# A change to a kernel

A Trainium2 kernel in raw Bass. Each change is traced through the code before it is run; then its result is given, and at the end why.

## The inputs

From the reference program:

~~~python
D_MODEL = 1024
BATCH = 1
SEQ = 256
DEPTH = 1
SSD_INNER = D_MODEL
SSD_HEAD_DIM = 64
SSD_HEADS = SSD_INNER // SSD_HEAD_DIM
SSD_GROUPS = 4
SSD_STATE = 128
SSD_CHUNK = 128
SSD_CONV = 4
SSD_BC = SSD_GROUPS * SSD_STATE
SSD_CONV_CH = SSD_INNER + 2 * SSD_BC
DT_MIN = 0.001
DT_MAX = 0.1
ATT_HEAD_DIM = 64
ATT_HEADS = D_MODEL // 128
ATT_INNER = ATT_HEADS * ATT_HEAD_DIM
Q_BLOCK = 128
N_GROUPS = 4
EXPERTS_PER_GROUP = 4
N_EXPERTS = N_GROUPS * EXPERTS_PER_GROUP
TOP_K = 2
EXPERT_FF = D_MODEL // 2
IN_SIZES = (SSD_INNER, SSD_CONV_CH, SSD_HEADS, ATT_INNER, ATT_INNER, ATT_INNER, ATT_HEADS, D_MODEL, D_MODEL)
N_IN = sum(IN_SIZES)
N_MOD = 6
DEEPNORM_ALPHA = (2 * DEPTH) ** 0.25
DEEPNORM_BETA = (8 * DEPTH) ** -0.25
LN_EPS = 1e-5
DEPTH_2 = 2
HEAD_DIM = 64
ROPE_THETA = 10000.0
NORM_EPS = 1e-6
QUERY_BLOCK = 128
N_MEM = 256
SWA_HEADS = 8
SWA_KV_HEADS = 2
SWA_WINDOW = 128
NSA_HEADS = 8
NSA_KV_GROUPS = 2
NSA_CMP_BLOCK = 32
NSA_CMP_STRIDE = 16
NSA_SEL_BLOCK = 64
def setup_inputs(seed=0):
    out = dict(first_inputs(seed))
    for name, value in second_inputs(seed + 1).items():
        if name != "x":
            out[name + "_2"] = value
    return out
def setup_inputs(seed=0):
    import zlib
    import numpy as np
    out = dict(_drawn_inputs(seed))
    spreads = {}
    factors = {'b_mod': 3.553,
     'conv_b': 5.441,
     'd_skip': 3.688,
     'ssd_norm_w': 4.55,
     'b_router_group': 6.046,
     'b_router_expert': 8.0,
     'swa_sinks_2': 3.651,
     'nsa_pe_k_2': 8.0,
     'mla_q_norm_2': 3.851,
     'norm_xattn_2': 3.464}
    for name, (base, spread) in spreads.items():
        noise = np.random.default_rng([zlib.crc32(name.encode()), seed]).standard_normal(out[name].shape)
        drawn = base * np.exp(spread * noise) if base else spread * noise
        out[name] = jnp.asarray(drawn.astype(out[name].dtype))
    for name, factor in factors.items():
        out[name] = (out[name] * factor).astype(out[name].dtype)
    return out
~~~

## The kernel

This version passes the check below. Parts that the changes do not touch are left out, as marked.

~~~python
from contextlib import ExitStack
import numpy as np
import concourse.bass as bass
from concourse import mybir
F32 = mybir.dt.float32
F32R = mybir.dt.float32r
I32 = mybir.dt.int32
ALU = mybir.AluOpType
ACT = mybir.ActivationFunctionType
AX_X = mybir.AxisListType.X
P = 128
SEQ = 256
TB = SEQ // P
D = 1024
KD = D // P
HALF = 512
# ... lines 17 to 19 left out
SSD_HEADS, SSD_P, SSD_GROUPS, SSD_N = 16, 64, 4, 128
SSD_R = SSD_HEADS // SSD_GROUPS
CONV_TILES = (D + 2 * SSD_GROUPS * SSD_N) // P
CONV_K = 4
FOX_HEADS = 8
# ... lines 25 to 35 left out
LAYERS = 2
HEADS, HD = 8, 64
# ... lines 38 to 40 left out
MLA_Q, MLA_KV, MLA_QK, MLA_ROPE = 384, 256, 96, 32
XH, XD = 4, 128
# ... lines 43 to 49 left out
SLOTS = 3
SLOT = KD * HALF
# ... lines 52 to 54 left out
    def __init__(self, ap, full, free, given=0):
        self.ap, self.full, self.free, self.given = ap, full, free, given
        self.start, self.per, self.uses, self.total = {}, {}, {}, given
    def begin(self, part, per_round):
        self.part, self.start[part], self.per[part], self.uses[part] = part, self.total, per_round, []
    def turn(self, name, rnd=0):
# ... lines 61 to 68 left out
    def nth(self, part, name, rnd=0):
        return self.start[part] + rnd * self.per[part] + self.uses[part].index(name) + 1
class Steps:
    def __init__(self, eng, sem):
        self.eng, self.sem, self.base, self.n, self.rnd, self.per = eng, sem, 0, 0, 0, 0
    def begin(self, rnd, per):
        self.n, self.rnd, self.per = 0, rnd, per
    def done(self, ins):
        ins.then_inc(self.sem, 1)
        self.n += 1
    def settle(self):
        self.eng.wait_ge(self.sem, self.base + self.rnd * self.per + self.n)
# ... lines 81 to 83 left out
        self.n, self.rnd, self.per = 0, 0, 0
class Named:
    def __init__(self, sem, **parts):
        self.sem, self.parts, self.start, total = sem, {}, {}, 0
        for part, (rounds, names) in parts.items():
            self.parts[part], self.start[part] = names, total
            total += rounds * len(names)
        self.total = total
    def at(self, part, name, rnd=0):
        names = self.parts[part]
        return self.start[part] + rnd * len(names) + names.index(name) + 1
# ... lines 95 to 102 stand in the diff
                + ["bra", "brb", "brc", "memk", "out0", "out1", "memv", "xq", "xo"]
                + [f"gu{i}" for i in range(KFF // 2)] + [f"fd{i}" for i in range(6)])
# ... lines 105 to 107 left out
SEL_STEPS = [("sel", pp, qb) for pp in range(2) for qb in range(TB)]
WIN_STEPS = [("win", pp, qb) for pp in range(2) for qb in range(TB)]
# ... lines 110 to 116 stand in the diff
    if name.startswith("in"):
        return KD * (IN_AT[int(name[2:]) + 1] - IN_AT[int(name[2:])])
    return (KFF % KF) * D if name == "fd5" else SLOT
# ... lines 120 to 132 left out
    place, at, landed = {}, 0, [0] * SLOTS
    for part, (rounds, names) in PARTS.items():
        per = [0] * SLOTS
# ... lines 136 to 145 left out
PLACE = place_chunks()
LAYER_USES = {"G0": 34, "G1": 34, "S": 27, "P": 27, "O": 44, "X": 28}
LAYER_DVE_STEPS = 132
def two_blocks(nc, t, out):
    with ExitStack() as ctx, nc.allow_non_contiguous_dma(reason="small vectors turned onto partitions"):
        def sb(name, shape, dt=F32):
            return ctx.enter_context(nc.sbuf_tensor(name, shape, dt))
        def sem(name):
            return ctx.enter_context(nc.semaphore(name))
# ... lines 155 to 160 stand in the diff
        ident = sb("ident", [P, P])
# ... lines 162 to 170 left out
        angle = sb("angle", [P, 4, TB, HD // 2])
# ... lines 172 to 177 left out
        bias24 = sb("bias24", [P, SSD_HEADS + FOX_HEADS])
        a_log_b = sb("a_log_b", [P, SSD_HEADS])
        d_skip_b = sb("d_skip_b", [P, SSD_HEADS])
        sp = sb("sp", [P, 6, TB, SSD_HEADS + FOX_HEADS])
        dt_a = sb("dt_a", [P, 5, TB, SSD_HEADS])
# ... lines 183 to 208 left out
        cmp_k = sb("cmp_k", [P, 2 * CMP])
# ... lines 210 to 215 stand in the diff
            assert at + n <= ARENA, (at, shape)
# ... lines 217 to 223 left out
        at = 0
# ... lines 225 to 244 left out
        PAD = SEQ + CONV_K - 1
        BIAS_ROW = P - (len(MOD_CHUNKS) - len(MOD_FIRST)) * (HALF // P)
        xbc_pad = view(at, CONV_TILES, PAD)
# ... lines 248 to 260 left out
        q_t, k_t, v_rows = view(at, 4, SEQ), view(at + 1024, 4, SEQ), view(at + 2048, TB, HALF)
# ... lines 262 to 266 left out
        S_AT = at
# ... lines 268 to 273 left out
        at = 0
# ... lines 275 to 310 left out
        at = S_AT + 3072
# ... lines 312 to 318 left out
        def view_r(name, at, *shape):
            return nc.alloc_sbuf_tensor_at(name, [P, *shape], F32R, offset=arena_at + at * 4)
# ... lines 321 to 326 stand in the diff
        o_high = {"a": view_r("oa_high", ROT_AT + 1024, KF, SEQ), "b": view_r("ob_high", KT_AT, KF, SEQ), "c": view_r("oc_high", KT_AT + 1024, KF, SEQ)}
# ... lines 328 to 335 left out
        S, PT = bank("s", 2, 2), bank("p", 4, 2)
        O, X = bank("o", 6, 1), bank("x", 7, 1)
        G, BANKS = (G0, G1), {"G0": G0, "G1": G1, "S": S, "P": PT, "O": O, "X": X}
# ... lines 339 to 353 left out
        in_c, in_vec = sem("in_c"), sem("in_vec")
# ... lines 355 to 357 left out
        sp_exp, sp_ln, sp_abs, sp_one = sem("sp_exp"), sem("sp_ln"), sem("sp_abs"), sem("sp_one")
        conv_done, conv_tanhed = sem("conv_done"), sem("conv_tanhed")
        angle_ready, sines_ready = sem("angle_ready"), sem("sines_ready")
        sums_exp, forget_ready = sem("sums_exp"), sem("forget_ready")
# ... lines 362 to 370 stand in the diff
        expert_landed = [sem(f"expert_landed_{name}") for name in PAIR_CHUNKS]
# ... lines 372 to 381 left out
        rows = Named(sem("rows_ready"), first=(1, ["h_left", "h_right", "gy", "mg", "h2"]),
# ... lines 383 to 393 left out
        def chunk(eng, part, name, rnd=0):
            slot, count, per = PLACE[part, name]
            eng.wait_ge(landed[slot], count + rnd * per)
            return ring[:, slot, :]
        def keys(w, k, n):
            return w[:, 0:k * n].rearrange("p (k n) -> p k n", n=n)
        block = ctx.enter_context(nc.Block())
        @block.tensor
        def _(pe):
# ... lines 403 to 417 left out
            def turn_rows(tag, pieces, rnd=0, size=P, ready={}):
                for r in range(0, len(pieces), 2):
# ... lines 420 to 423 left out
                    for i, piece in enumerate(pieces[r:r + 2]):
                        for tb in range(TB):
# ... lines 426 to 437 stand in the diff
                for tb in blocks:
                    b = banks_of(part, tag)[tb]
                    claim(b, tag, rnd)
                    both = passes(lhs, w)
                    for k in range(nk):
                        for i, (x, a) in enumerate(both):
                            ins = pe.matmul(b.ap[:, 0:n], x[:, k, tb * P:(tb + 1) * P], a[:, k, lo:lo + n],
                                            start=k == 0 and i == 0, stop=k == nk - 1 and i == len(both) - 1)
                    ins.then_inc(b.full, 1)
                if last:
                    used[part, name] = (b, tag)
            def product_turned(part, name, tag, rhs, w, nk, rnd=0):
                for f in range(4):
                    b = G[f // 2]
                    if f % 2 == 0:
                        claim(b, tag, rnd)
                    for k in range(nk):
                        both = passes(w, rhs)
                        for i, (a, x) in enumerate(both):
                            ins = pe.matmul(b.ap[:, (f % 2) * SEQ:(f % 2 + 1) * SEQ], a[:, k, f * P:(f + 1) * P], x[:, k, :],
                                            start=k == 0 and i == 0, stop=k == nk - 1 and i == len(both) - 1)
                    if f % 2:
                        ins.then_inc(b.full, 1)
                used[part, name] = (G1, tag)
# ... lines 462 to 547 left out
            turn_rows("h", [lambda tb, k=k: h_rows[:, tb, k * P:(k + 1) * P] for k in range(KD)],
                      ready={0: (rows.sem, rows.at("first", "h_left")), 2: (rows.sem, rows.at("first", "h_right"))})
# ... lines 550 to 561 stand in the diff
                pe.wait_ge(b.free, b.nth("first", "v"))
            pe.wait_ge(forget_ready, 1)
# ... lines 564 to 591 left out
            for c in range(TB):
                for g in range(SSD_GROUPS):
                    b = G[g % 2]
                    claim(b, f"seg{c}{g}")
                    for r in range(SSD_R):
                        h = g * SSD_R + r
# ... lines 598 to 604 stand in the diff
            for g in range(SSD_GROUPS):
# ... lines 606 to 612 stand in the diff
# ... lines 613 to 620 left out
# ... lines 621 to 639 stand in the diff
# ... lines 640 to 737 left out
                pe.wait_ge(rows.sem, rows.at("layer", "mix", l))
# ... lines 739 to 746 left out
                pe.wait_ge(rows.sem, rows.at("layer", "lat", l))
# ... lines 748 to 758 left out
                pe.wait_ge(rows.sem, rows.at("layer", "twice", l))
                turn_rows("nsc", [pair(kc_twice, 0, i) for i in range(4)], l)
                pe.wait_ge(rows.sem, rows.at("layer", "swa", l))
# ... lines 762 to 765 left out
                pe.wait_ge(rows.sem, rows.at("layer", "nsa", l))
# ... lines 767 to 772 left out
                pe.wait_ge(rows.sem, rows.at("layer", "blk", l))
# ... lines 774 to 780 left out
                pe.wait_ge(rows.sem, rows.at("layer", "hcv", l))
# ... lines 782 to 800 left out
                    pe.wait_ge(probs.sem, probs.at("layer", tag, l))
# ... lines 802 to 811 left out
                pe.wait_ge(rows.sem, rows.at("layer", "mk", l))
# ... lines 813 to 818 left out
                        pe.wait_ge(rows.sem, rows.at("layer", "ob", l))
# ... lines 820 to 824 left out
                        pe.wait_ge(rows.sem, rows.at("layer", "mem", l))
# ... lines 826 to 829 left out
                pe.wait_ge(rows.sem, rows.at("layer", "merged", l))
# ... lines 831 to 835 left out
                pe.wait_ge(rows.sem, rows.at("layer", "xattn", l))
# ... lines 837 to 846 left out
                pe.wait_ge(rows.sem, rows.at("layer", "ffn", l))
# ... lines 848 to 872 left out
        def _(sync):
# ... lines 874 to 906 left out
            def load(part, name, rnd=0):
# ... lines 908 to 927 left out
                for d, s in zip(dsts, pieces):
                    sync.dma_start(d, s).then_inc(landed[slot], 16)
                last[slot] = (part, name, rnd)
            sync.dma_start(c_col[:, :], t["c"].rearrange("a (p k) -> p (a k)", p=P)).then_inc(in_c, 16)
            for name in FIRST_CHUNKS:
# ... lines 933 to 939 stand in the diff
            def load_pair(p, q):
                for j, name in enumerate(PAIR_CHUNKS):
                    where, count = done_with[name]
# ... lines 943 to 1012 left out
        def _(act):
# ... lines 1014 to 1028 left out
            def copy_turned(part, tag, n, dst, rnd=0, size=P):
                for r in range(n):
                    b = (X, O)[r % 2]
                    d = dst(r)
                    act.wait_ge(b.full, b.nth(part, f"{tag}{r}", rnd))
                    act.activation(d, b.ap[0:size, 0:d.shape[1] * SEQ].rearrange("p (k n) -> p k n", n=SEQ), ACT.Copy).then_inc(b.free, 1)
            def take(part, name, dst, func=ACT.Copy, scale=1.0, rnd=0):
                for i, b in enumerate(banks_of(part, name)):
                    d = dst(i)
                    act.wait_ge(b.full, b.nth(part, name, rnd))
                    src = b.ap[:, 0:d.free_size()]
                    if len(d.shape) == 3:
                        src = src.rearrange("p (a n) -> p a n", n=d.shape[2])
                    act.activation(d, src, func, scale=scale).then_inc(b.free, 1)
# ... lines 1043 to 1050 stand in the diff
                n = chunk_size(name)
                act.activation(high_w[name][:, 0:n], ring[:, slot, 0:n], ACT.Copy).then_inc(high_ready.sem, 1)
# ... lines 1053 to 1073 left out
            def attention(part, steps, rnd=0, filler=None, between={}):
                exp_step(part, steps[0], rnd)
                for n, step in enumerate(steps):
# ... lines 1077 to 1082 left out
                    act.activation(probs_t[:, :, 0:kb, :], PT.ap[:, :].rearrange("p (i b n) -> p i b n", i=4, b=2)[:, :, 0:kb, :], ACT.Copy)\
# ... lines 1084 to 1113 stand in the diff
                b, i = G[tb], int(name[2:])
                act.wait_ge(b.full, b.nth("first", name))
                act.activation(gate_ssd[:, tb, i * HALF:(i + 1) * HALF], b.ap[:, :], ACT.Tanh, scale=0.5).then_inc(b.free, 1)
# ... lines 1117 to 1120 left out
            act.activation(dt_a[:, 4], dt_a[:, 4], ACT.Exp).then_inc(sums_exp, 1)
            act.wait_ge(O.full, O.nth("first", "b_rows"))
            act.activation(b_rows[:, :, :], O.ap[:, :].rearrange("p (g n) -> p g n", n=SSD_N), ACT.Copy).then_inc(O.free, 1)
# ... lines 1124 to 1133 stand in the diff
            copy_turned("first", "mg", 4, lambda r: h_t[:, 2 * r:2 * r + 2, :])
# ... lines 1135 to 1171 left out
                def done(tag):
                    b = banks_of("layer", tag)[1]
                    return b.full, b.nth("layer", tag, l)
                make_high("in1", l, (last_used, l + 1))
                act.wait_ge(x_ready.sem, x_ready.start["layer"] + l)
# ... lines 1177 to 1187 left out
                act.wait_ge(var_ready.sem, var_ready.at("layer", "qn", l))
# ... lines 1189 to 1210 left out
                    act.wait_ge(masked.sem, masked.at("layer", tag, l))
# ... lines 1212 to 1266 left out
        def _(dve):
# ... lines 1268 to 1270 left out
            def across(v, n):
                return v.unsqueeze(1).broadcast_to([v.shape[0], n, v.shape[1]])
# ... lines 1273 to 1278 left out
            def turned_low(tag, tiles, dst, high, rnd, gains=None, whole=None):
                for k in range(tiles):
                    b, i = (X, O)[k // 2 % 2], k % 2
                    if i == 0:
                        dve.wait_ge(x_high.sem, x_high.at("layer", f"{tag}{k // 2}", rnd))
# ... lines 1284 to 1288 left out
                    elif i == 1:
                        ins = dve.tensor_tensor(dst[:, k - 1:k + 1, :], b.ap[:, :].rearrange("p (k n) -> p k n", n=SEQ),
# ... lines 1291 to 1296 stand in the diff
                dve.wait_ge(rstd_ready.sem, rstd_ready.at(part, name, rnd))
# ... lines 1298 to 1392 left out
            def add_modulation(i):
                slot, count, _ = PLACE["first", MOD_CHUNKS[i]]
                w, total = keys(ring[:, slot, :], KD, HALF), mod_cols(i)
                dve.wait_ge(landed[slot], count)
                for k in range(KD):
                    if k == 0:
                        ins = dve.tensor_scalar(total, w[:, k, :], c_act[:, k:k + 1], None, ALU.mult)
                    else:
                        ins = dve.scalar_tensor_tensor(total, w[:, k, :], c_act[:, k:k + 1], total, ALU.mult, ALU.add)
                    if k < KD - 1:
                        st.done(ins)
                        st.settle()
                ins.then_inc(mod_parts, 1)
            def take_modulation(i):
                b = mod_bank(i)
                dve.wait_ge(b.full, b.nth("first", MOD_CHUNKS[i]))
                plus = 0.0 if i // 2 in (0, 3) else 1.0
                dve.tensor_scalar(mod_cols(i), b.ap[:, 0:HALF], plus, None, ALU.add).then_inc(b.free, 1)
# ... lines 1411 to 1416 left out
            for half, name in enumerate(("h_left", "h_right")):
# ... lines 1418 to 1422 left out
                scale_shift(h_rows[:, :, cols], mod[:, 1, cols], mod[:, 0, cols]).then_inc(rows.sem, 1)
            dve.wait_ge(X.full, X.nth("first", "conv_col"))
# ... lines 1425 to 1430 stand in the diff
            st.settle()
            for tb in range(TB):
                st.done(dve.tensor_scalar(angle[:, 2, tb, :], inv_freq[:, :], pos_f[:, tb:tb + 1], None, ALU.mult))
# ... lines 1434 to 1452 left out
            dve.wait_ge(sines_ready, 1)
            hh = HD // 2
            st.done(dve.tensor_copy(rope_c[:, :, 0:hh], angle[:, 1]))
# ... lines 1456 to 1499 stand in the diff
                    for tile in range(4 * c, 4 * c + 4):
# ... lines 1501 to 1511 left out
                ins.then_inc(conv_done, 1)
# ... lines 1513 to 1530 stand in the diff
                    dve.wait_ge(b.full, b.nth("first", f"att{half}"))
# ... lines 1532 to 1559 left out
            for i in range(TB * SSD_GROUPS):
# ... lines 1561 to 1566 stand in the diff
            dve.wait_ge(S.full, S.nth("first", "yo"))
            dve.tensor_tensor(xs[:, 0], S.ap[:, :].rearrange("p (h d) -> p h d", d=SSD_P), over(dt_a[:, 3, 1, :], SSD_P), ALU.mult).then_inc(S.free, 1)
# ... lines 1569 to 1573 left out
# ... lines 1574 to 1579 stand in the diff
                    dve.wait_ge(b.full, b.nth("first", f"so{i}"))
                    dve.scalar_tensor_tensor(gate_ssd[:, tb, cols], gate_ssd[:, tb, cols], 1.0, b.ap[:, :], ALU.add, ALU.mult).then_inc(b.free, 1)
# ... lines 1582 to 1588 stand in the diff
# ... lines 1589 to 1603 left out
# ... lines 1604 to 1609 stand in the diff
            for b in G:
# ... lines 1611 to 1720 left out
# ... lines 1721 to 1731 stand in the diff
                    st.done(dve.tensor_scalar(w2_k[:, i, :], w2[:, 0, :], 0.5, None, ALU.mult))
# ... lines 1733 to 1746 stand in the diff
# ... lines 1747 to 1763 left out
# ... lines 1764 to 1771 stand in the diff
                rope([(by_head(nsa_q[:, tb, :]), by_head(proj[:, tb, C_BQ:C_KC]), tb) for tb in range(TB)]
                     + [(by_head(nsa_k[:, tb, 0:P]), by_head(proj[:, tb, C_KS:C_VS]), tb) for tb in range(TB)]
                     + [(by_head(nsa_k[:, tb, P:]), by_head(proj[:, tb, C_KW:C_VW]), tb) for tb in range(TB)], hh, cos64, sin64).then_inc(rows.sem, 1)
# ... lines 1775 to 1779 left out
                rms_rows("layer", "kvn", MLA_KV, RMS_EPS, lambda tb: proj[:, tb, C_KV:C_KR], lambda tb: lat[:, tb, MLA_Q:], l).then_inc(rows.sem, 1)
# ... lines 1781 to 1787 left out
                dve.wait_ge(rows.sem, rows.at("layer", "nsa", l))
# ... lines 1789 to 1860 left out
                def branch(i):
# ... lines 1862 to 1868 stand in the diff
# ... lines 1869 to 1879 left out
# ... lines 1880 to 1907 stand in the diff
                        x = x_rows[:, tb, half * HALF:(half + 1) * HALF]
# ... lines 1909 to 1915 stand in the diff
                    dve.wait_ge(ff_high_ready, l * (KFF // 2) + c + 1)
                    dve.tensor_tensor(ff_low[:, 2 * c:2 * c + 2, :], v, ff_high[:, 2 * c:2 * c + 2, :].bitcast(F32), ALU.subtract).then_inc(ff_low_ready, 1)
                for c in range(KFF // 2):
                    dve.wait_ge(gate_tanhed, l * (KFF // 2) + c + 1)
                    dve.scalar_tensor_tensor(ff_tmp[:, 2 + c % 2, :], ff_tmp[:, c % 2, :], 1.0, G0.ap[:, :], ALU.add, ALU.mult).then_inc(G0.free, 1)
                    dve.wait_ge(G1.full, G1.nth("layer", f"gu{c}", l))
# ... lines 1922 to 1933 stand in the diff
# ... lines 1934 to 1968 left out
~~~

## The check

Each version is built for the chip and then run in the instruction-level simulator with its race detector on. The run must end, and the outputs must be finite and agree with the reference within bounds. A version can fail by a data race, a semaphore race, a deadlock, NaN or inf, wrong values, a read of memory that it has not written, or a refusal by the build. The simulator fills memory that was never written with NaN and refuses most reads of bytes that still belong to an earlier tile.

## Change 1, to the kernel above

~~~diff
--- before.py
+++ after.py
@@ -95,8 +95,8 @@
 MOD_CHUNKS = [f"mod{i}" for i in range(6 * D // HALF)]
 MOD_FIRST = [MOD_CHUNKS[i] for i in (0, 2, 1, 3)]
 MOD_SUMMED = [0, 2, 8, 9, 10, 11]
-FIRST_CHUNKS = (MOD_FIRST + ["dtf"] + [f"xbc{i}" for i in range(4)] + ["q", "k", "v", "mod8", "z0", "mod9", "z1", "mod10", "ga0", "mod11", "ga1",
-                "gs0", "att", "gs1", "mod4", "so0", "so1", "mod5", "o0", "o1", "mod6", "mod7"])
+FIRST_CHUNKS = (MOD_FIRST + ["dtf"] + [f"xbc{i}" for i in range(4)] + ["q", "k", "v", "z0", "z1", "ga0", "ga1", "mod8", "gs0", "mod9", "att", "gs1",
+                "mod4", "so0", "so1", "mod10", "mod5", "o0", "o1", "mod11", "mod6", "mod7"])
 PAIR_CHUNKS = ["gate0", "up0", "gate1", "up1", "down0", "down1"]
 GATE_CHUNKS = [f"g{i}" for i in range(6)]
 LAYER_CHUNKS = ([f"in{i}" for i in IN_ORDER] + ["g0", "qb", "kvb", "g1", "g2", "cmp", "g3", "g4", "g5"]
@@ -110,7 +110,8 @@
 MLA_STEPS = [("mla", pp, qb) for pp in range(2) for qb in range(TB)]
 X_STEPS = [("x", 0, qb) for qb in range(TB)]
 LAYER_STEPS = SWA_STEPS + CMP_STEPS + SEL_STEPS + WIN_STEPS + MLA_STEPS + X_STEPS
-FILLERS = {("fox", 0, 0): ("gs0", 0), ("swa", 0, 0): "g1", ("sel", 0, 0): "g5"}
+FILLERS = {("fox", 0, 0): ("gs0", 0), ("fox", 0, 1): ("gs0", 1), ("swa", 0, 0): "g1", ("sel", 0, 0): "g5"}
+FIRST_SPLIT = [f"xbc{i}" for i in range(4)] + ["q", "k", "v", "z0", "z1", "ga0", "ga1"]
 SPLIT = [f"in{i}" for i in IN_ORDER] + ["bra", "brb", "brc", "memk", "out0", "out1", "memv", "xq", "xo"] + [f"gu{i}" for i in range(KFF // 2)] + [f"fd{i}" for i in range(6)]
 SPLIT_X = [f"{tag}{i}" for tag, n in (("mix", 4), ("oa", 2), ("ob", 2), ("oc", 2), ("mem", 4), ("mg", 4), ("hx", 4), ("ox", 2), ("hf", 4)) for i in range(n)]
 def chunk_size(name):
@@ -155,6 +156,7 @@
         ring_at = -(-nc.sbuf_base // 32) * 32
         ring = sb("ring", [P, SLOTS, SLOT])
         x_rows = sb("x_rows", [P, TB, D])
+        h_rows_at = -(-nc.sbuf_base // 32) * 32
         h_rows = sb("h_rows", [P, TB, D])
         h_t_at = -(-nc.sbuf_base // 32) * 32
         h_t = sb("h_t", [P, KD, SEQ])
@@ -210,6 +212,7 @@
         arena_at = -(-nc.sbuf_base // 32) * 32
         arena = sb("arena", [P, ARENA])
         ring_r = nc.alloc_sbuf_tensor_at("ring_r", [P, SLOTS, SLOT], F32R, offset=ring_at)
+        first_low = nc.alloc_sbuf_tensor_at("first_low", [P, KD, SEQ], F32R, offset=h_rows_at)
         h_t_r = nc.alloc_sbuf_tensor_at("h_t_r", [P, KD, SEQ], F32R, offset=h_t_at)
         def view(at, *shape):
             n = int(np.prod(shape))
@@ -321,6 +324,9 @@
         early_places = view_r("early_w0", QT_AT + SLOT, SLOT), view_r("early_w1", QT_AT, SLOT)
         late_places = view_r("late_w0", 0, SLOT), view_r("late_w1", LAT_AT, SLOT)
         high_w = {name: (early_places if name.startswith("in") else late_places)[i % 2] for i, name in enumerate(SPLIT)}
+        first_places = view_r("first_w0", S_AT - 2048, SLOT), view_r("first_w1", 0, SLOT)
+        high_w.update({name: first_places[i % 2] for i, name in enumerate(FIRST_SPLIT)})
+        first_high = view_r("first_high", 6 * D + CONV_TILES * SEQ, KD, SEQ)
         mix_high, mix_low = view_r("mix_high", LAT_AT, KD, SEQ), view_r("mix_low", LAT_AT + KD * SEQ, KD, SEQ)
         ROT_AT, KT_AT = QT_AT - 2816, QT_AT + 2048
         o_low = {"a": view_r("oa_low", LAT_AT - 1024, KF, SEQ), "b": view_r("ob_low", SLOT, KF, SEQ), "c": view_r("oc_low", ROT_AT, KF, SEQ)}
@@ -362,9 +368,10 @@
         seg_exp, seg_cut, decay_ready = sem("seg_exp"), sem("seg_cut"), sem("decay_ready")
         conv_ready, xdt_ready = sem("conv_ready"), sem("xdt_ready")
         route_in, route_out = sem("route_in"), sem("route_out")
-        high_ready = Named(sem("high_ready"), layer=(LAYERS, SPLIT))
-        low_ready = Named(sem("low_ready"), layer=(LAYERS, SPLIT))
+        high_ready = Named(sem("high_ready"), first=(1, FIRST_SPLIT), layer=(LAYERS, SPLIT))
+        low_ready = Named(sem("low_ready"), first=(1, FIRST_SPLIT), layer=(LAYERS, SPLIT))
         x_high = Named(sem("x_high"), layer=(LAYERS, SPLIT_X))
+        first_low_ready = sem("first_low_ready")
         ff_high_ready, ff_low_ready = sem("ff_high_ready"), sem("ff_low_ready")
         gate_tanhed, ff_used = sem("gate_tanhed"), sem("ff_used")
         picked_ready, rounds_ready, sums_cleared = sem("picked_ready"), sem("rounds_ready"), sem("sums_cleared")
@@ -426,12 +433,12 @@
                             ins = pe.transpose(b.ap[0:size, i * SEQ + tb * P:i * SEQ + (tb + 1) * P], piece(tb), ident[:, :])
                     ins.then_inc(b.full, 1)
             def weights(part, name, k, n, rnd=0):
-                if part == "layer" and name in SPLIT:
-                    return split_chunk(name, k, n, rnd)
+                if name in (SPLIT if part == "layer" else FIRST_SPLIT):
+                    return split_chunk(name, k, n, rnd, part)
                 return keys(chunk(pe, part, name, rnd), k, n)
-            def split_chunk(name, k, n, rnd):
-                pe.wait_ge(low_ready.sem, low_ready.at("layer", name, rnd))
-                return keys(high_w[name], k, n), keys(ring_r[:, PLACE["layer", name][0], :], k, n)
+            def split_chunk(name, k, n, rnd, part="layer"):
+                pe.wait_ge(low_ready.sem, low_ready.at(part, name, rnd))
+                return keys(high_w[name], k, n), keys(ring_r[:, PLACE[part, name][0], :], k, n)
             def passes(lhs, rhs):
                 return [(lhs[0], rhs[0]), (lhs[0], rhs[1]), (lhs[1], rhs[0])] if isinstance(lhs, tuple) else [(lhs, rhs)]
             def product_rows(part, name, tag, lhs, w, nk, lo, n, rnd=0, last=True, blocks=range(TB)):
@@ -550,12 +557,14 @@
             turned("first", "h", 4)
             w = chunk(pe, "first", "dtf")[:, 0:KD * 24].rearrange("p (k n) -> p k n", n=24)
             product_rows("first", "dtf", "dtf", h_t, w, KD, 0, 24)
-            for name in ["xbc0", "xbc1", "xbc2", "xbc3", "q", "k"]:
-                product_turned("first", name, name, h_t, keys(chunk(pe, "first", name), KD, HALF), KD)
-            for name, i in (("v", None), ("z0", 8), ("z1", 9), ("ga0", 10), ("ga1", 11)):
-                product_rows("first", name, name, h_t, keys(chunk(pe, "first", name), KD, HALF), KD, 0, HALF)
-                if i:
-                    modulation(i)
+            pe.wait_ge(first_low_ready, 1)
+            for name in FIRST_SPLIT:
+                w, x = weights("first", name, KD, HALF), (first_high, first_low)
+                if name in ("v", "z0", "z1", "ga0", "ga1"):
+                    product_rows("first", name, name, x, w, KD, 0, HALF)
+                else:
+                    product_turned("first", name, name, x, w, KD)
+            modulation(8)
             def gate_half(name, tb):
                 product_rows("first", name, name, h_t, keys(chunk(pe, "first", name), KD, HALF), KD, 0, HALF, last=tb == 1, blocks=(tb,))
             for b in G:
@@ -598,7 +607,7 @@
                         ins = pe.matmul(b.ap[:, r * P:(r + 1) * P], dt_a[:, 1, c, h:h + 1].broadcast_to([P, P]), tri[:, 0:P],
                                         start=True, stop=True)
                     ins.then_inc(b.full, 1)
-            gate_half("gs0", 1)
+            gate_half("gs1", 0)
             pe.wait_ge(xdt_ready, 1)
             pe.wait_ge(O.free, O.nth("first", "b_rows"))
             claim(S, "states")
@@ -606,7 +615,8 @@
                 ins = pe.matmul(S.ap[:, g * SEQ:(g + 1) * SEQ], b_rows[:, g, :],
                                 x_end[:, g * SSD_R:(g + 1) * SSD_R, :].rearrange("p h d -> p (h d)"), start=True, stop=True)
             ins.then_inc(S.full, 1)
-            gate_half("gs1", 0)
+            gate_half("gs1", 1)
+            modulation(9)
             for c in range(TB):
                 claim(PT, f"yd{c}")
                 for g in range(SSD_GROUPS):
@@ -621,19 +631,20 @@
             for g in range(SSD_GROUPS):
                 ins = pe.matmul(S.ap[:, g * SEQ:(g + 1) * SEQ], conv[:, 12 + g, P:SEQ], states[:, g, :], start=True, stop=True)
             ins.then_inc(S.full, 1)
-            gate_half("gs1", 1)
             modulation(4)
             pe.wait_ge(rows.sem, rows.at("first", "gy"))
             turn_rows("gy", [lambda tb, k=k: ssd_y[:, tb, k * P:(k + 1) * P] for k in range(KD)])
             turned("first", "gy", 4)
             for name in ["so0", "so1"]:
                 product_rows("first", name, name, y_turned, keys(chunk(pe, "first", name), KD, HALF), KD, 0, HALF)
+            modulation(10)
             modulation(5)
             pe.wait_ge(rows.sem, rows.at("first", "mg"))
             turn_rows("mg", [lambda tb, k=k: gate_att[:, tb, k * P:(k + 1) * P] for k in range(KD)])
             turned("first", "mg", 4)
             for name in ["o0", "o1"]:
                 product_rows("first", name, name, h_t, keys(chunk(pe, "first", name), KD, HALF), KD, 0, HALF)
+            modulation(11)
             modulation(6)
             modulation(7)
             pe.wait_ge(rows.sem, rows.at("first", "h2"))
@@ -933,7 +944,10 @@
                 load("first", name)
             for name, use, rnd in last:
                 where, what = used[name, use]
-                sync.wait_ge(where.full, where.nth(name, what, rnd))
+                if isinstance(where, Bank):
+                    sync.wait_ge(where.full, where.nth(name, what, rnd))
+                else:
+                    sync.wait_ge(where, what(rnd))
             done_with = {"gate0": (expert_used, lambda q: q * 3 + 5), "up0": (M0.full, lambda q: M0.nth("moe", "hidden0", q)),
                          "gate1": (expert_used, lambda q: q * 3 + 6), "up1": (M1.full, lambda q: M1.nth("moe", "hidden1", q)),
                          "down0": (expert_used, lambda q: q * 3 + 7), "down1": (MX.full, lambda q: MX.nth("moe", "out", q))}
@@ -1043,8 +1057,8 @@
             def square_rows(part, name, src, junk, rnd=0):
                 act.activation(junk(0), src(0), ACT.Square, accum_out=square_sum[:, 0:1])
                 act.activation(junk(1), src(1), ACT.Square, accum_out=square_sum[:, 1:2]).then_inc(squares.sem, 1)
-            def make_high(name, rnd, *free):
-                slot, count, per = PLACE["layer", name]
+            def make_high(name, rnd, *free, part="layer"):
+                slot, count, per = PLACE[part, name]
                 act.wait_ge(landed[slot], count + rnd * per)
                 for where, value in free:
                     act.wait_ge(where, value)
@@ -1084,30 +1098,42 @@
                         .then_inc(PT.free, 1)
                     if n in between:
                         between[n]()
-            copy_turned("first", "h", 4, lambda r: h_t[:, 2 * r:2 * r + 2, :])
-            act.wait_ge(angle_ready, 1)
-            act.activation(angle[:, 0:2], angle[:, 0:2], ACT.Sin).then_inc(sines_ready, 1)
+            make_high("xbc0", 0, part="first")
+            for r in range(4):
+                b = (X, O)[r % 2]
+                act.wait_ge(b.full, b.nth("first", f"h{r}"))
+                for dst in (h_t, first_high):
+                    ins = act.activation(dst[:, 2 * r:2 * r + 2, :], b.ap[:, :].rearrange("p (k n) -> p k n", n=SEQ), ACT.Copy)
+                ins.then_inc(b.free, 1)
+            make_high("xbc1", 0, (rows.sem, rows.at("first", "h_right")), part="first")
             def conv_gate(c):
                 act.wait_ge(conv_done, c + 1)
                 act.activation(conv_tanh[:, 4 * c:4 * c + 4, :], conv[:, 4 * c:4 * c + 4, :], ACT.Tanh).then_inc(conv_tanhed, 1)
+            act.wait_ge(sp_abs, 1)
+            act.activation(a_log_b[:, :], a_log_b[:, :], ACT.Exp)
+            act.activation(sp[:, 1], sp[:, 1], ACT.Exp, scale=-1.0).then_inc(sp_exp, 1)
+            act.wait_ge(sp_one, 1)
+            act.activation(sp[:, 3], sp[:, 2], ACT.Ln).then_inc(sp_ln, 1)
+            def take_first(name, *how):
+                take("first", name, *how)
+                if FIRST_SPLIT.index(name) + 2 < len(FIRST_SPLIT):
+                    make_high(FIRST_SPLIT[FIRST_SPLIT.index(name) + 2], 0, part="first")
             for i in range(4):
-                take("first", f"xbc{i}", lambda j, i=i: xbc_pad[:, 4 * i + 2 * j:4 * i + 2 * j + 2, CONV_K - 1:])
+                take_first(f"xbc{i}", lambda j, i=i: xbc_pad[:, 4 * i + 2 * j:4 * i + 2 * j + 2, CONV_K - 1:])
                 if i == 0:
-                    act.wait_ge(sp_abs, 1)
-                    act.activation(a_log_b[:, :], a_log_b[:, :], ACT.Exp)
-                    act.activation(sp[:, 1], sp[:, 1], ACT.Exp, scale=-1.0).then_inc(sp_exp, 1)
-                    act.wait_ge(sp_one, 1)
-                    act.activation(sp[:, 3], sp[:, 2], ACT.Ln).then_inc(sp_ln, 1)
+                    act.wait_ge(angle_ready, 1)
+                    act.activation(angle[:, 0:2], angle[:, 0:2], ACT.Sin).then_inc(sines_ready, 1)
                 else:
                     conv_gate(i - 1)
-            take("first", "q", lambda j: q_t[:, 2 * j:2 * j + 2, :])
+            take_first("q", lambda j: q_t[:, 2 * j:2 * j + 2, :])
             conv_gate(3)
-            take("first", "k", lambda j: k_t[:, 2 * j:2 * j + 2, :])
-            take("first", "v", lambda j: v_rows[:, j, :])
+            take_first("k", lambda j: k_t[:, 2 * j:2 * j + 2, :])
+            take_first("v", lambda j: v_rows[:, j, :])
             for i in range(2):
                 for tb, b in enumerate(G):
                     act.wait_ge(b.full, b.nth("first", f"z{i}"))
                     act.activation(z_silu[:, tb, i * HALF:(i + 1) * HALF], b.ap[:, :], ACT.Tanh, scale=0.5).then_inc(z_tanhed, 1)
+                make_high(f"ga{i}", 0, part="first")
             for i in range(2):
                 take("first", f"ga{i}", lambda tb, i=i: gate_att[:, tb, i * HALF:(i + 1) * HALF], ACT.Tanh, 0.5)
             def take_gate_half(name, tb):
@@ -1124,10 +1150,9 @@
             for i in range(TB * SSD_GROUPS):
                 act.wait_ge(seg_cut, i + 1)
                 act.activation(decay[:, i], decay[:, i], ACT.Exp).then_inc(seg_exp, 1)
-            take_gate_half("gs0", 1)
+            take_gate_half("gs1", 0)
             act.wait_ge(S.full, S.nth("first", "states"))
             act.activation(states[:, :, :], S.ap[:, :].rearrange("p (g n) -> p g n", n=SSD_R * SSD_P), ACT.Copy).then_inc(S.free, 1)
-            take_gate_half("gs1", 0)
             take_gate_half("gs1", 1)
             act.wait_ge(gy_ready, 1)
             square_rows("first", "gy", lambda tb: ssd_y[:, tb, :], lambda tb: z_silu[:, tb, :])
@@ -1291,6 +1316,10 @@
                                                 high[:, k - 1:k + 1, :].bitcast(F32), ALU.subtract)
                     if i == 1:
                         ins.then_inc(b.free, 1)
+            def make_low(name, part="layer", rnd=0):
+                n, slot = chunk_size(name), PLACE[part, name][0]
+                dve.wait_ge(high_ready.sem, high_ready.at(part, name, rnd))
+                dve.tensor_tensor(ring_r[:, slot, 0:n], ring[:, slot, 0:n], high_w[name][:, 0:n].bitcast(F32), ALU.subtract).then_inc(low_ready.sem, 1)
             def rms_rows(part, name, n, eps, src, dst, rnd=0):
                 dve.wait_ge(squares.sem, squares.at(part, name, rnd))
                 dve.tensor_scalar(var_in[:, :], square_sum[:, :], 1.0 / n, eps, ALU.mult, ALU.add).then_inc(var_ready.sem, 1)
@@ -1425,6 +1454,44 @@
             nc_ = CONV_TILES * (CONV_K + 1)
             st.done(dve.tensor_scalar(conv_col[:, 0:nc_], X.ap[:, 0:nc_], 0.5, None, ALU.mult))
             dve.tensor_copy(conv_col[:, nc_:], X.ap[:, nc_:nc_ + KD]).then_inc(X.free, 1)
+            make_low("xbc0", "first")
+            for b, r in ((X, 2), (O, 3)):
+                dve.wait_ge(b.free, b.nth("first", f"h{r}"))
+            dve.tensor_tensor(first_low[:, :, :], h_t[:, :, :], first_high[:, :, :].bitcast(F32), ALU.subtract).then_inc(first_low_ready, 1)
+            for tb, b in enumerate(G):
+                dve.wait_ge(b.full, b.nth("first", "dtf"))
+                dve.tensor_tensor(sp[:, 0, tb, :], b.ap[:, 0:24], bias24[:, :], ALU.add).then_inc(b.free, 1)
+            for b in G:
+                dve.wait_ge(b.free, b.nth("first", "dtf"))
+            st.done(dve.tensor_scalar(sp[:, 0, :, SSD_HEADS:], sp[:, 0, :, SSD_HEADS:], -1.0, None, ALU.mult))
+            st.settle()
+            dve.scalar_tensor_tensor(sp[:, 1], sp[:, 0], -1.0, sp[:, 0], ALU.mult, ALU.max).then_inc(sp_abs, 1)
+            dve.wait_ge(sp_exp, 1)
+            dve.tensor_scalar(sp[:, 2], sp[:, 1], 1.0, None, ALU.add).then_inc(sp_one, 1)
+            dve.wait_ge(sp_one, 1)
+            st.done(dve.tensor_scalar(sp[:, 4], sp[:, 2], -1.0, None, ALU.add))
+            st.settle()
+            st.done(dve.tensor_scalar(sp[:, 5], sp[:, 4], 0.0, None, ALU.is_equal))
+            st.settle()
+            st.done(dve.tensor_tensor(sp[:, 4], sp[:, 4], sp[:, 5], ALU.add))
+            st.settle()
+            st.done(dve.reciprocal(sp[:, 4], sp[:, 4]))
+            st.done(dve.tensor_tensor(sp[:, 5], sp[:, 5], sp[:, 1], ALU.mult))
+            st.settle()
+            st.done(dve.tensor_tensor(sp[:, 4], sp[:, 4], sp[:, 1], ALU.mult))
+            st.settle()
+            dve.wait_ge(sp_ln, 1)
+            st.done(dve.tensor_tensor(sp[:, 3], sp[:, 3], sp[:, 4], ALU.mult))
+            st.settle()
+            st.done(dve.tensor_tensor(sp[:, 3], sp[:, 3], sp[:, 5], ALU.add))
+            st.settle()
+            st.done(dve.scalar_tensor_tensor(sp[:, 5], sp[:, 0], 0.0, sp[:, 3], ALU.max, ALU.add))
+            st.settle()
+            st.done(dve.tensor_copy(dt_a[:, 0], sp[:, 5, :, 0:SSD_HEADS]))
+            st.done(dve.tensor_scalar(sp[:, 5, :, SSD_HEADS:], sp[:, 5, :, SSD_HEADS:], HD ** 0.5, None, ALU.mult))
+            st.settle()
+            dve.scalar_tensor_tensor(dt_a[:, 1], dt_a[:, 0], -1.0, across(a_log_b[:, :], TB), ALU.mult, ALU.mult).then_inc(forget_ready, 1)
+            make_low("xbc1", "first")
             dve.wait_ge(consts, 1)
             dve.wait_ge(in_vec, 16 * 7)
             st.done(dve.tensor_copy(pos_f[:, :], pos_i[:, :]))
@@ -1456,44 +1523,12 @@
             st.done(dve.tensor_copy(rope_c[:, :, hh:], angle[:, 1]))
             st.done(dve.tensor_scalar(rope_s[:, :, 0:hh], angle[:, 0], -1.0, None, ALU.mult))
             st.done(dve.tensor_copy(rope_s[:, :, hh:], angle[:, 0]))
-            for tb, b in enumerate(G):
-                dve.wait_ge(b.full, b.nth("first", "dtf"))
-                dve.tensor_tensor(sp[:, 0, tb, :], b.ap[:, 0:24], bias24[:, :], ALU.add).then_inc(b.free, 1)
-            for b in G:
-                dve.wait_ge(b.free, b.nth("first", "dtf"))
-            st.done(dve.tensor_scalar(sp[:, 0, :, SSD_HEADS:], sp[:, 0, :, SSD_HEADS:], -1.0, None, ALU.mult))
-            st.settle()
-            dve.scalar_tensor_tensor(sp[:, 1], sp[:, 0], -1.0, sp[:, 0], ALU.mult, ALU.max).then_inc(sp_abs, 1)
-            dve.wait_ge(sp_exp, 1)
-            dve.tensor_scalar(sp[:, 2], sp[:, 1], 1.0, None, ALU.add).then_inc(sp_one, 1)
-            dve.wait_ge(sp_one, 1)
-            st.done(dve.tensor_scalar(sp[:, 4], sp[:, 2], -1.0, None, ALU.add))
-            st.settle()
-            st.done(dve.tensor_scalar(sp[:, 5], sp[:, 4], 0.0, None, ALU.is_equal))
-            st.settle()
-            st.done(dve.tensor_tensor(sp[:, 4], sp[:, 4], sp[:, 5], ALU.add))
-            st.settle()
-            st.done(dve.reciprocal(sp[:, 4], sp[:, 4]))
-            st.done(dve.tensor_tensor(sp[:, 5], sp[:, 5], sp[:, 1], ALU.mult))
-            st.settle()
-            st.done(dve.tensor_tensor(sp[:, 4], sp[:, 4], sp[:, 1], ALU.mult))
-            st.settle()
-            dve.wait_ge(sp_ln, 1)
-            st.done(dve.tensor_tensor(sp[:, 3], sp[:, 3], sp[:, 4], ALU.mult))
-            st.settle()
-            st.done(dve.tensor_tensor(sp[:, 3], sp[:, 3], sp[:, 5], ALU.add))
-            st.settle()
-            st.done(dve.scalar_tensor_tensor(sp[:, 5], sp[:, 0], 0.0, sp[:, 3], ALU.max, ALU.add))
-            st.settle()
-            st.done(dve.tensor_copy(dt_a[:, 0], sp[:, 5, :, 0:SSD_HEADS]))
-            st.done(dve.tensor_scalar(sp[:, 5, :, SSD_HEADS:], sp[:, 5, :, SSD_HEADS:], HD ** 0.5, None, ALU.mult))
-            st.settle()
-            dve.scalar_tensor_tensor(dt_a[:, 1], dt_a[:, 0], -1.0, across(a_log_b[:, :], TB), ALU.mult, ALU.mult).then_inc(forget_ready, 1)
             def conv_gate(c):
                 dve.wait_ge(conv_tanhed, c + 1)
                 u = conv[:, 4 * c:4 * c + 4, :]
                 dve.scalar_tensor_tensor(u, conv_tanh[:, 4 * c:4 * c + 4, :], 1.0, u, ALU.add, ALU.mult).then_inc(conv_ready, 1)
             for c in range(4):
+                make_low(FIRST_SPLIT[c + 2], "first")
                 for b in G:
                     dve.wait_ge(b.free, b.nth("first", f"xbc{c}"))
                 for j in range(CONV_K):
@@ -1513,18 +1548,18 @@
                 if c:
                     conv_gate(c - 1)
             conv_gate(3)
-            add_modulation(8)
+            for name in ["v", "z0", "z1"]:
+                make_low(name, "first")
             for i in range(2):
                 for tb, b in enumerate(G):
                     z = z_silu[:, tb, i * HALF:(i + 1) * HALF]
                     dve.wait_ge(z_tanhed, 2 * i + tb + 1)
                     dve.scalar_tensor_tensor(z, z, 1.0, b.ap[:, :], ALU.add, ALU.mult).then_inc(b.free, 1)
-                take_modulation(8 + i)
-                add_modulation(9 + i)
-            take_modulation(10)
-            add_modulation(11)
-            take_modulation(11)
+                make_low(f"ga{i}", "first")
+            add_modulation(8)
+            take_modulation(8)
             attention("first", FOX_STEPS, lambda s: fox_o[:, s[2], s[1] * SEQ:(s[1] + 1) * SEQ].rearrange("p (r f d) -> p f r d", f=2, d=HD))
+            add_modulation(9)
             for half in range(2):
                 for tb, b in enumerate(G):
                     d = gate_att[:, tb, half * HALF:(half + 1) * HALF]
@@ -1561,6 +1596,7 @@
                 dve.wait_ge(seg_exp, i + 1)
                 dve.tensor_tensor(decay[:, i], decay[:, i], across(cb[:, i, :], SSD_R), ALU.mult).then_inc(decay_ready, 1)
             st.settle()
+            take_modulation(9)
             for c in range(TB):
                 dve.wait_ge(PT.full, PT.nth("first", f"yd{c}"))
                 dve.tensor_tensor(ssd_y[:, c, :], PT.ap[:, :], ssd_y[:, c, :], ALU.add).then_inc(PT.free, 1)
@@ -1574,6 +1610,7 @@
             rms_rows("first", "gy", D, LN_EPS, lambda tb: ssd_y[:, tb, :], lambda tb: ssd_y[:, tb, :]).then_inc(rows.sem, 1)
             take_modulation(4)
             gain_turned("first", "gy", KD, y_turned, conv_col[:, nc_:])
+            add_modulation(10)
             for i in range(2):
                 for tb, b in enumerate(G):
                     cols = slice(i * HALF, (i + 1) * HALF)
@@ -1582,7 +1619,9 @@
             for b in G:
                 dve.wait_ge(b.free, b.nth("first", "so1"))
             dve.tensor_tensor(gate_att[:, :, :], gate_att[:, :, :], gate_ssd[:, :, :], ALU.add).then_inc(rows.sem, 1)
+            take_modulation(10)
             take_modulation(5)
+            add_modulation(11)
             def residual_norm(part, name, gain, shift):
                 st.done(dve.scalar_tensor_tensor(resid[:, :, :], x_rows[:, :, :], ALPHA, resid[:, :, :], ALU.mult, ALU.add))
                 st.settle()
@@ -1604,6 +1643,7 @@
             for i in (6, 7):
                 dve.wait_ge(mod_bank(i).free, mod_bank(i).nth("first", MOD_CHUNKS[i]))
             scale_shift(h_rows[:, :, :], mod[:, 4, :], mod[:, 3, :]).then_inc(rows.sem, 1)
+            take_modulation(11)
             for tb, b in enumerate(G):
                 dve.wait_ge(b.full, b.nth("first", "route"))
                 dve.tensor_tensor(rt[:, tb, :], b.ap[:, 0:N_GROUPS + N_EXPERTS], route_b[:, :], ALU.add).then_inc(b.free, 1)
@@ -1721,11 +1761,6 @@
             st.end()
             with dve.Fori(0, LAYERS) as l:
                 st.begin(l, LAYER_DVE_STEPS)
-                def make_low(name):
-                    n = chunk_size(name)
-                    w = ring[:, PLACE["layer", name][0], 0:n]
-                    dve.wait_ge(high_ready.sem, high_ready.at("layer", name, l))
-                    dve.tensor_tensor(ring_r[:, PLACE["layer", name][0], 0:n], w, high_w[name][:, 0:n].bitcast(F32), ALU.subtract).then_inc(low_ready.sem, 1)
                 dve.wait_ge(in_layer, 16 * 11 + l * (16 * 11))
                 st.done(dve.tensor_scalar(sink_neg[:, :], sink_neg[:, :], -1.0, None, ALU.mult))
                 for i in range(2):
@@ -1733,14 +1768,14 @@
                 st.done(dve.tensor_scalar(w2_v[:, :], w2[:, 1, :], 0.5, None, ALU.mult))
                 dve.wait_ge(X.full, X.nth("layer", "g_col", l))
                 dve.tensor_copy(g_col[:, :], X.ap[:, 0:G_END]).then_inc(X.free, 1)
-                make_low("in1")
+                make_low("in1", rnd=l)
                 rms_rows("layer", "mix", D, RMS_EPS, lambda tb: x_rows[:, tb, :], lambda tb: h_rows[:, tb, :], l).then_inc(rows.sem, 1)
                 dve.wait_ge(X.free, X.nth("layer", "g_col", l))
                 dve.sem_inc(g_col_ready, 1)
                 turned_low("mix", KD, mix_low, mix_high, l, g_col[:, G_MIX:], h_t)
-                make_low("in0")
-                make_low("in2")
-                make_low("in3")
+                make_low("in0", rnd=l)
+                make_low("in2", rnd=l)
+                make_low("in3", rnd=l)
                 def rope(pieces, half, cos, sin):
                     at_t, made = 0, []
                     for dst, src, tb in pieces:
@@ -1764,8 +1799,8 @@
                 for b in G:
                     dve.wait_ge(b.free, b.nth("layer", "in0", l))
                 rope([(by_head(swa_r[:, tb, :]), by_head(proj[:, tb, 0:C_AV]), tb) for tb in range(TB)], hh, cos64, sin64).then_inc(rows.sem, 1)
-                make_low("in4")
-                make_low("in5")
+                make_low("in4", rnd=l)
+                make_low("in5", rnd=l)
                 for b in G:
                     dve.wait_ge(b.free, b.nth("layer", "in4", l))
                 dve.wait_ge(rows.sem, rows.at("layer", "swa", l))
@@ -1862,7 +1897,7 @@
                     return lambda s: branch_g[:, s[2], :].rearrange("p (f a r b) -> p f a r b", f=2, a=2, b=3)[:, :, s[1], :, i]
                 attention("layer", SEL_STEPS + WIN_STEPS, crossed(o_b), l, lambda s: branch(1 if s[0] == "sel" else 2)(s), end=rows.sem)
                 attention("layer", MLA_STEPS, lambda s: o_c[:, s[2], s[1] * SEQ:(s[1] + 1) * SEQ].rearrange("p (i d) -> p i d", d=HD), l,
-                          between={0: lambda: make_low("bra"), 1: lambda: make_low("brb")})
+                          between={0: lambda: make_low("bra", rnd=l), 1: lambda: make_low("brb", rnd=l)})
                 for name in "abc":
                     turned_low(f"o{name}", KF, o_low[name], o_high[name], l)
                 for j, name in enumerate("abc"):
@@ -1880,28 +1915,28 @@
                     if j == 1:
                         st.settle()
                     if j == 0:
-                        make_low("brc")
+                        make_low("brc", rnd=l)
                         rms_rows("layer", "mem", D, RMS_EPS, lambda tb: mem_rows[:, tb, :], lambda tb: mem_rows[:, tb, :], l).then_inc(rows.sem, 1)
                     if j == 1:
                         turned_low("mem", KD, mem_low, mem_high, l, g_col[:, G_MEM:])
-                        make_low("memk")
+                        make_low("memk", rnd=l)
                 ins.then_inc(rows.sem, 1)
-                make_low("out0")
+                make_low("out0", rnd=l)
                 turned_low("mg", KD, h_low, mg_high, l)
-                make_low("out1")
+                make_low("out1", rnd=l)
                 for i in range(2):
                     for tb, b in enumerate(banks_of("layer", f"out{i}")):
                         x = x_rows[:, tb, i * HALF:(i + 1) * HALF]
                         dve.wait_ge(b.full, b.nth("layer", f"out{i}", l))
                         dve.scalar_tensor_tensor(x, b.ap[:, 0:HALF], 0.5, x, ALU.mult, ALU.add).then_inc(b.free, 1)
                     if i == 0:
-                        make_low("memv")
+                        make_low("memv", rnd=l)
                 rms_rows("layer", "xattn", D, RMS_EPS, lambda tb: x_rows[:, tb, :], lambda tb: h_rows[:, tb, :], l).then_inc(rows.sem, 1)
-                make_low("xq")
+                make_low("xq", rnd=l)
                 turned_low("hx", KD, h_low, hx_high, l, g_col[:, G_XATTN:])
-                make_low("xo")
+                make_low("xo", rnd=l)
                 attention("layer", X_STEPS, lambda s: o_a[:, s[2], :].rearrange("p (i d) -> p i d", d=XD), l, None, XD)
-                make_low("gu0")
+                make_low("gu0", rnd=l)
                 turned_low("ox", KF, o_low["x"], o_high["x"], l)
                 for half in range(2):
                     for tb, b in enumerate(banks_of("layer", f"xo{half}")):
@@ -1909,7 +1944,7 @@
                         dve.wait_ge(b.full, b.nth("layer", f"xo{half}", l))
                         dve.tensor_tensor(x, b.ap[:, 0:HALF], x, ALU.add).then_inc(b.free, 1)
                 rms_rows("layer", "ffn", D, RMS_EPS, lambda tb: x_rows[:, tb, :], lambda tb: h_rows[:, tb, :], l).then_inc(rows.sem, 1)
-                make_low("gu1")
+                make_low("gu1", rnd=l)
                 turned_low("hf", KD, h_low, hf_high, l, g_col[:, G_FFN:])
                 def hidden_low(c):
                     v = ff_t[:, 2 * c:2 * c + 2, :]
@@ -1922,12 +1957,12 @@
                     dve.wait_ge(G0.free, G0.nth("layer", f"gu{c}", l))
                     dve.tensor_tensor(ff_t[:, 2 * c:2 * c + 2, :].rearrange("p k n -> p (k n)"), ff_tmp[:, 2 + c % 2, :], G1.ap[:, :], ALU.mult)\
                         .then_inc(G1.free, 1)
-                    make_low(SPLIT[SPLIT.index(f"gu{c}") + 2])
+                    make_low(SPLIT[SPLIT.index(f"gu{c}") + 2], rnd=l)
                     if c:
                         hidden_low(c - 1)
                 hidden_low(KFF // 2 - 1)
                 for c in range(2, 6):
-                    make_low(f"fd{c}")
+                    make_low(f"fd{c}", rnd=l)
                 for tb, b in enumerate((S, PT)):
                     x = x_rows[:, tb, :]
                     dve.wait_ge(b.full, b.nth("layer", "ffd", l))
~~~

### Trace

1. Hunks in order.
- FIRST_CHUNKS: mod8 to mod11 move later, z and ga move earlier.
- FILLERS gains ("fox",0,1): ("gs0",1). FIRST_SPLIT has 11 names.
- New aliases: first_low over h_rows, first_w0 and first_w1 in the arena, first_high at arena word 10240.
- high_ready and low_ready gain a "first" part; first_low_ready is new.
- PE: the eleven products take split operands. modulation(8) follows ga1, 9 follows gs1, 10 follows so1, 11 follows o1. The gate halves shift by one place.
- sync: the final waits also accept a plain semaphore.
- ACT: h is copied twice, make_high runs two names ahead, and Sin moves behind xbc0.
- DVE: make_low is hoisted and takes rnd, the sp block moves earlier, and modulation adds and takes are respread.

2. Does each split name get one high and one low, in order? ACT makes xbc0 and xbc1. take_first then makes index+2: xbc0 gives xbc2, xbc1 gives xbc3, xbc2 gives q, xbc3 gives k, q gives v, k gives z0, v gives z1. The z loop makes ga0 and ga1. That is 11. DVE makes xbc0, xbc1, then `FIRST_SPLIT[c + 2]` for c=0..3 (xbc2, xbc3, q, k), then v, z0, z1, ga0, ga1. That is also 11, in the same order. Layer calls now pass `rnd=l`, and Named adds the new start of 11.

3. May first_w0 be overwritten for index i+2? The write follows `b.full` of index i on both banks. PE began i only after low_ready i, so DVE's read is finished as well. For ga0 (place 1, previously z0) the loop has waited for z0 full on G0 and G1. For ga1 (place 0, previously z1) it has waited for z1. These reuses close.

4. Does the early phase deadlock?
- ACT makes xbc0 high, copies h0..h3, waits h_right, then makes xbc1.
- DVE waits conv_col and high xbc0, makes the low, then waits X.free for h2 and O.free for h3, and writes first_low.
- PE runs dtf after the h copies, so DVE's sp block gets G full. ACT answers sp_abs and sp_one after xbc1 high. DVE then makes xbc1 low.
- PE does xbc0. ACT takes it, makes xbc2, then waits angle_ready, which DVE has reached. DVE waits sines_ready, then makes xbc2 low at c=0.
- Middle trip c=2: low q needs take xbc2; ACT before it needed conv_done 1, given at c=0.
- Last trip c=3: low k follows take xbc3, behind conv_done 2. conv_gate(3) on DVE needs ACT's take of q, whose low was made at c=2.
No cycle appears.

5. Are operands legal and bytes written? first_low is 8*256=2048 words, exactly h_rows' 2*1024. The waits on h2 and h3 free put the write behind every transpose of h_rows. The printed next writer of h_rows is scale_shift for h2, behind PE's ga1. ACT and DVE write the F32R views that PE reads; both engines may write SBUF. The subtraction reads h_t and first_high after both copies, because free is incremented on the second copy, and the Trainium skill states that ScalarE's queue is strict FIFO.

6. first_w1 is arena 0..4096. If mod begins at 0, that covers mod rows 0..3. Rows 0 and 1 are last read by h_right, and make_high of xbc1 waits for it. Rows 2 and 3 belong to chunks 4..7, taken after ga1. Chunks 8..11 are rows 4 and 5, at 4096..6144. The layout agrees with `6 * D + CONV_TILES * SEQ` placing first_high behind mod and conv. The views at 10240..12288 and around S_AT are left out, so that overlap stays unproved.

7. The sp block now stands before `dve.wait_ge(consts, 1)` and `dve.wait_ge(in_vec, 16 * 7)`. Who orders bias24 and a_log_b? DVE has waited X.full for conv_col, whose PE source must itself have been loaded. If those vectors share in_vec, of its counts only the full 112 proves any of them landed, since the Trainium skill says completions of several DMAs mix on one semaphore. PE's wait is left out. The order is likely inherited transitively, but it is not printed. ACT reads a_log_b behind sp_abs, so it follows DVE.

8. Ring order, taken as cyclic over three slots: mod8 slot 1, gs0 2, mod9 0, att 1, gs1 2, mod4 0, so0 1, so1 2, mod10 0, mod5 1, o0 2, o1 0, mod11 1, mod6 2, mod7 0.
- mod9 follows ga1; DVE adds it after fox. att needs mod8 added; gs1 needs both gs0 halves, now fox fillers.
- mod10 needs mod4 used on PE; DVE adds it after gy turned.
- mod11 needs mod5 used, and DVE has taken 5 before adding 11. mod7 needs o1.
mod11 can now be last in its slot, and the sync branch handles its semaphore. The summed order 8, 9, 10, 11 still matches MOD_SUMMED.

9. Gate halves: PE claims seg, gs1 half 0, states, gs1 half 1, modulation(9), yd. ACT takes gs1 0, states, gs1 1. DVE takes modulation 9 before yd. These are consistent on any bank. gs0 half 1 has no printed ACT taker except through the filler, whose call is left out; the tuple form of FILLERS suggests a general lookup.

10. PE order is modulation 11, 6, 7, then h2. DVE waits for the banks of 6 and 7 to be free, increments h2, and only then runs take_modulation(11). Would 11 hold the bank that 7 or 6 claims? If mod_bank(11) equals either, PE's claim waits on a free that DVE gives only after that chunk, and everything stops. mod_bank's definition is left out. With distinct banks, h2's turn may wait for 11, and DVE gives that after incrementing h2, so no cycle remains. modulation 10 before 5 is taken in the same order and closes on either bank choice.

11. The sp block moved whole, with the same number of st.done calls, so the later settle counts stand.

12. Weighing: no printed line gives a definite fault. The riskiest new access is the high-weight place over live arena bytes, closed for first_w1 by the h_right wait and by each product's full. The strongest remaining doubts are the bank of modulation 11, which would be a deadlock, then the moved in_vec wait, which would be a data race. The printed dependencies favour a pass.

Verdict before the run: it passes the check (chance of passing: 62 in 100).

### Result

The version failed with a data race.

~~~text
RaceCondition: Single-core race (core 0)
READ(bias24) without proper synchronization with prior op WRITE(bias24) that updates in_vec to 16, but this READ only waited on in_vec >= 0. The prior op is SDMA packets on HWDGE queue of Activation (qActDynamicHW) engines 0,1,2,3,4,5,6,7,8,9,10,11,12,13,14,15 (#6 on engine 0).
Prior Instruction I-6040 : ACT DMACopy out=[dt.float32@bias24_set:[[24, 128], [1, 16]]] in=[dt.float32@in_dt_bias_dram_set:[[0, 128], [1, 16]]] queue=qActDynamicHW mode=Copy oob_is_err=True cce_op=AluOpType.bypass single_packet=False ant_dge_precooked=True  update:S[in_vec]+=16
Current Instruction I-7242 : DVE TensorTensor wait:S[g0_full]>=2 out=[dt.float32@sp_set:[[288, 128], [1, 24]]] in=[dt.float32@ps_g0_set:[[512, 128], [1, 24]], dt.float32@bias24_set:[[24, 128], [1, 24]]] op=AluOpType.add  update:S[g0_free]++1
~~~

## Trying a fix

Step 7 names this fault, though it leaned towards an inherited order. I-7242 is the moved read of bias24 with g0_full>=2; I-6040 is its load raising in_vec to 16. "Only waited on in_vec >= 0" refutes inheritance, so the full 16 * 7 must precede the sp block.

~~~diff
--- before.py
+++ after.py
@@ -1459,4 +1459,5 @@
                 dve.wait_ge(b.free, b.nth("first", f"h{r}"))
             dve.tensor_tensor(first_low[:, :, :], h_t[:, :, :], first_high[:, :, :].bitcast(F32), ALU.subtract).then_inc(first_low_ready, 1)
+            dve.wait_ge(in_vec, 16 * 7)
             for tb, b in enumerate(G):
                 dve.wait_ge(b.full, b.nth("first", "dtf"))
~~~

The count 16 * 7 now stands before the first bias24 read, and sp_abs carries the order to ACT's a_log_b. The later equal wait is harmless, and no increment changes. The loads likely precede ACT's h copies, so no deadlock should follow. Hidden faults remain possible: the arena places of first_w0 and first_high, and the bank of modulation 11, rest on left-out lines. Chance of passing: 72 in 100.

The patched version passed the check.

The pass confirms that the fault was the missing wait and that the early wait meets no deadlock; the patched version was not run on a chip. The patch cures the fault and keeps the whole change. It gives up starting the sp block before the seven loads of `in_vec` have landed. The later equal wait is now redundant. That the loads precede ACT's copies, and that `a_log_b` rides on `in_vec`, were guesses at left-out lines; the pass alone does not show either.

## Why change 1 failed

The deciding rule is that a read needs something that proves its own load has landed, directly or through a chain; here that was the wait on `in_vec`. The Trainium skill's DMA page adds that only the full awaited increment shows that data has landed. With the seven loads in flight together on `in_vec`, of its counts only the total of 112 proves any one. Before the change, DVE's program order behind `dve.wait_ge(in_vec, 16 * 7)` protected the block.

A chip has no ordering here either, so a slow load would put stale bias values into `sp` (not run).

The trace in hindsight. Step 7 found the exact place and asked who orders `bias24`, then let it go with "The order is likely inherited transitively". It leaned on `X.full` for `conv_col` to carry the loads of other vectors. Nothing printed says so: `conv_col` is a different tensor. The position of the `in_vec` wait ahead of the block in the old order was the evidence.

Step 12 then ranked an unseen bank clash in modulation 11 above this race. Its sentence "The printed dependencies favour a pass" was false too, for no printed dependency orders the load of `bias24` before the moved read. The first run stopped at the race. The patched version keeps the order of modulation 11 and passes, so that deadlock is absent there.

The places in step 3, the trips in step 4 and the slots in step 8 recount correctly.

To carry over. When a block is hoisted on one engine, list every input it reads and every semaphore wait it jumps over. A wait on another tensor's bank does not stand in for the load's own semaphore unless printed lines show the chain.
